# A change to a kernel

A Trainium2 kernel in Tile. Each change is traced through the code before it is run; then its result is given, and at the end why.

## The inputs

From the reference program:

~~~python
D_MODEL = 1024
BATCH = 1
SEQ = 1024
DEPTH = 1
N_MIXERS = 2
POOL_EXPAND = 2
D_POOL = POOL_EXPAND * D_MODEL
POOL_WINDOWS = (2, 4, 8, 16)
N_POOL_GROUPS = len(POOL_WINDOWS)
POOL_GROUP = D_POOL // N_POOL_GROUPS
HEAD_DIM = 64
N_HEADS = D_MODEL // HEAD_DIM
N_KV = 4
HPG = N_HEADS // N_KV
D_ATT = N_HEADS * HEAD_DIM
D_KV = N_KV * HEAD_DIM
N_BRANCH = 3
CMP_BLOCK = 32
CMP_STRIDE = 16
CMP_HIDDEN = 4 * HEAD_DIM
SEL_BLOCK = 64
SEL_TOPN = 8
WINDOW = 256
Q_BLOCK = 64
NSA_SPLITS = (D_ATT, D_KV, D_KV, D_KV, D_KV, D_KV, D_KV, D_ATT, N_BRANCH * N_HEADS)
NSA_VALUE_SLOTS = (2, 4, 6)
D_NSA_IN = sum(NSA_SPLITS)
N_POOL_LAYERS = (DEPTH + N_MIXERS - 1) // N_MIXERS
N_NSA_LAYERS = DEPTH // N_MIXERS
DN_ALPHA = (2.0 * DEPTH) ** 0.25
DN_BETA = (8.0 * DEPTH) ** -0.25
LN_EPS = 1e-5
NEG_INF = -1e30
FORCE_SCORE = 1e9
DEPTH_2 = 2
GRID_W = 64
CTX_LEN = 256
N_HEADS_2 = D_MODEL // HEAD_DIM
A_KV_HEADS = 4
A_GROUPS = N_HEADS_2 // A_KV_HEADS
A_WINDOW = 128
A_BLOCK = 128
def setup_inputs(seed=0):
    out = dict(first_inputs(seed))
    for name, value in second_inputs(seed + 1).items():
        if name != "x":
            out[name + "_2"] = value
    return out
def setup_inputs(seed=0):
    import zlib
    import numpy as np
    out = dict(_drawn_inputs(seed))
    spreads = {}
    factors = {'ln_b': 2.734,
     'pool_scale': 79.561,
     'b_ada_2': 8.0,
     'a_sink_2': 44.691,
     'b_rel_bias_2': 4.474,
     'ctx_2': 2.864}
    for name, (base, spread) in spreads.items():
        noise = np.random.default_rng([zlib.crc32(name.encode()), seed]).standard_normal(out[name].shape)
        drawn = base * np.exp(spread * noise) if base else spread * noise
        out[name] = __import__('jax').numpy.asarray(drawn.astype(out[name].dtype))
    for name, factor in factors.items():
        out[name] = (out[name] * factor).astype(out[name].dtype)
    return out
~~~

## The kernel

This version passes the check below. Parts that the changes do not touch are left out, as marked.

~~~python
import itertools
from contextlib import ExitStack
import numpy as np
import concourse.bass as bass
import concourse.tile as tile
from concourse import mybir
F32 = mybir.dt.float32
F32R = mybir.dt.float32r
AF = mybir.ActivationFunctionType
OP = mybir.AluOpType
PSUM = bass.MemoryType.PSUM
DRAM = bass.MemoryType.DRAM
P = 128
D = 1024
S = 1024
C = 256
KT = D // P
HD = 64
H = 16
KV = 4
WINDOWS = (2, 4, 8, 16)
EPS = 1e-5
ALPHA1 = 2.0 ** 0.25
ALPHA2 = 4.0 ** 0.25
NEG = -1e30
HALO = 16
BT_LEN = 489
SPILLED = 8
P_SLOTS = 21
CTX_RATE = 0.7
GROUPS = ((0, 3), (3, 6), (6, 8))
R_GA, R_BA, R_GATEA, R_SCA, R_SHCA, R_GATECA, R_GB, R_BB, R_GATEB, R_GCB, R_BCB = range(11)
def f32(ap):
    return ap.bitcast(F32)
def pump(gen, n):
    for _ in range(n):
        if next(gen, StopIteration) is StopIteration:
            return
def chain(*gens):
    for g in gens:
        yield from g
def mix(a, b, n):
    live = [a, b]
    while live:
        for g, k in ((a, n), (b, 1)):
            for _ in range(k):
                if g in live and next(g, StopIteration) is StopIteration:
                    live.remove(g)
        yield
def drive(main, fill, rate):
    due = 0.0
    for _ in main:
        due += rate
        while due >= 1.0:
            due -= 1.0
            if next(fill, StopIteration) is StopIteration:
                rate = due = 0.0
class Kernel:
    def __init__(self, ctx, tc, io, dbg=None):
        self.ctx, self.tc, self.nc, self.io = ctx, tc, tc.nc, io
        self.dbg = dbg or {}
    def pool(self, stack, name, bufs=1, space=None):
        kw = {} if space is None else {"space": space}
        return stack.enter_context(
            self.tc.tile_pool(name=name, bufs=bufs, reuse_waits="tile", **kw)
        )
    def mm(self, out, lhsT, rhs, start, stop):
        self.nc.tensor.matmul(out, lhsT, rhs, start=start, stop=stop)
    def split(self, hi, lo, src, lo_eng):
        self.nc.scalar.copy(hi, src)
        lo_eng.tensor_tensor(lo, src, f32(hi), op=OP.subtract)
    def load_w(self, src):
        nc = self.nc
        raw = self.wp.tile([P, 512], F32, name="w_raw", tag="wr")
        nc.sync.dma_start(raw, src)
        hi = self.wp.tile([P, 512], F32R, name="w_hi", tag="wh")
        lo = self.wp.tile([P, 512], F32R, name="w_lo", tag="wl")
        self.split(hi, lo, raw, next(self.lo_eng))
        return hi, lo
    def mm3(self, outs, wh, wl, first, last):
        for ps, xh, _ in outs:
            self.mm(ps, wh, xh, first, False)
        for ps, _, xl in outs:
            self.mm(ps, wh, xl, False, False)
        for ps, xh, _ in outs:
            self.mm(ps, wl, xh, False, last)
    def proj(self, w, outs, nk=KT):
        for half in range(nk // 4):
            hi, lo = self.load_w(w[:, half * 512:(half + 1) * 512])
            for k in range(4):
                kt = half * 4 + k
                sl = slice(k * P, (k + 1) * P)
                self.mm3([(ps, xh(kt), xl(kt)) for ps, xh, xl in outs],
                         hi[:, sl], lo[:, sl], kt == 0, kt == nk - 1)
                yield
    def u_slices(self, c0, c1):
        return (lambda kt: self.UH[:, kt, c0:c1]), (lambda kt: self.UL[:, kt, c0:c1])
    def proj_seq(self, w, psum_tile, done):
        ws = [self.load_w(w[:, h * 512:(h + 1) * 512]) for h in range(2)]
        for c in range(2):
            ps = psum_tile()
            xh, xl = self.u_slices(c * 512, (c + 1) * 512)
            for kt in range(KT):
                hi, lo = ws[kt // 4]
                sl = slice((kt % 4) * P, (kt % 4 + 1) * P)
                self.mm3([(ps, xh(kt), xl(kt))], hi[:, sl], lo[:, sl], kt == 0, kt == KT - 1)
                yield
            done(c, ps)
            yield
    def row(self, pool, src, name, **kw):
        t = pool.tile([P, D], F32, name=name, **kw)
        self.nc.sync.dma_start(t, src.partition_broadcast(P))
        return t
    def transpose_split(self, src, trp, hi_of, lo_of, tag="tr"):
        nc = self.nc
        for b in range(2):
            pt = trp.tile([P, 4, P], F32, name="tr", tag=tag)
            for j in range(4):
                k = 4 * b + j
                nc.tensor.transpose(pt[:, j, :], src[:, k * P:(k + 1) * P], self.ident)
            hi = hi_of(b)
            nc.scalar.copy(hi, pt)
            nc.vector.tensor_tensor(lo_of(b), pt, f32(hi), op=OP.subtract)
    def normalise(self, r, out):
        nc, sm = self.nc, self.small
        st = sm.tile([P, 2, 6], F32, name="bn_st", tag="bn_st")
        for b in range(2):
            nc.vector.bn_stats(st[:, b, :], r[:, b * 512:(b + 1) * 512])
        mv = sm.tile([P, 4], F32, name="bn_mv", tag="bn_mv")
        nc.vector.bn_aggr(mv[:, 0:2], st)
        nc.vector.tensor_scalar(mv[:, 2:3], mv[:, 1:2], EPS, None, op0=OP.add)
        nc.gpsimd.tensor_tensor(mv[:, 2:3], mv[:, 2:3], self.mhalf, op=OP.pow)
        nc.vector.scalar_tensor_tensor(mv[:, 3:4], mv[:, 0:1], -1.0, mv[:, 2:3], op0=OP.mult, op1=OP.mult)
        nc.scalar.activation(out, r, AF.Identity, bias=mv[:, 3:4], scale=mv[:, 2:3])
    def silu2(self, out, z):
        nc = self.nc
        nc.scalar.activation(out, z, AF.Tanh, scale=0.5)
        nc.vector.scalar_tensor_tensor(out, out, 1.0, z, op0=OP.add, op1=OP.mult)
    def setup(self):
        nc, io, ctx = self.nc, self.io, self.ctx
        cp = self.cp = self.pool(ctx, "const")
        self.small = self.pool(ctx, "small", 4)
        self.up = self.pool(ctx, "u")
        self.wp = self.pool(ctx, "w", 4)
        self.dram = self.pool(ctx, "scratch", space=DRAM)
        self.ident = cp.tile([P, P], F32, name="ident")
        nc.sync.dma_start(self.ident, io["ident"])
        self.mhalf = cp.tile([P, 1], F32, name="mhalf")
        nc.vector.memset(self.mhalf, -0.5)
        self.ones = cp.tile([P, 2], F32R, name="ones")
        nc.vector.memset(f32(self.ones), 1.0)
        self.negsink = cp.tile([P, H], F32, name="negsink")
        nc.sync.dma_start(self.negsink, io["sink"].partition_broadcast(P))
        nc.vector.tensor_scalar(self.negsink, self.negsink, -1.0, None, op0=OP.mult)
        self.hscale = cp.tile([P, 16], F32, name="hscale")
        nc.sync.dma_start(self.hscale, io["pool_scale"])
        nc.vector.tensor_scalar(self.hscale, self.hscale, 0.5, None, op0=OP.mult)
        self.cinv = cp.tile([P, 16], F32, name="cinv")
        nc.sync.dma_start(self.cinv, io["cinv"])
        cc = cp.tile([P, 16], F32, name="cc")
        nc.sync.dma_start(cc, io["cvec"])
        self.sc = cp.tile([P, 16], F32, name="sc")
        self.silu2(self.sc, cc)
        nc.vector.tensor_scalar(self.sc, self.sc, 0.5, None, op0=OP.mult)
        d = self.dram
        self.rows = d.tile([11, D], F32, name="rows")
        self.x1s = d.tile([S, D], F32, name="x1s")
        self.hs = d.tile([S, D], F32, name="hs")
        self.kca = d.tile([KV, P, 768], F32, name="kca")
        self.kcb = d.tile([H, P, 768], F32, name="kcb")
        self.gsp = d.tile([SPILLED, P, S], F32, name="gsp")
        self.osp = d.tile([2, KT, 2, P, S], F32, name="osp")
    def new_u(self):
        self.UH = self.up.tile([P, KT, S], F32R, name="UH", tag="UH")
        self.UL = self.up.tile([P, KT, S], F32R, name="UL", tag="UL")
    def ada(self, layer, sp, ax):
        nc, io = self.nc, self.io
        got = {}
        for part in range(3):
            who = (0, 1) if layer == 0 or part < 2 else (0,)
            acc = [sp.tile([P, D], F32, name=f"acc{w}", tag="s") for w in who]
            for kt in range(KT):
                raw = sp.tile([P, D], F32, name="ada_w", tag="s")
                nc.sync.dma_start(raw, io["w_ada"][layer, part, kt])
                for w in who:
                    col = self.sc[:, w * 8 + kt:w * 8 + kt + 1]
                    if kt == 0:
                        nc.vector.tensor_scalar(acc[w], raw, col, None, op0=OP.mult)
                    else:
                        nc.vector.scalar_tensor_tensor(acc[w], raw, col, acc[w], op0=OP.mult, op1=OP.add)
                yield
            brow = sp.tile([1, D], F32, name="brow", tag="s")
            nc.sync.dma_start(brow, io["b_ada"][layer, part:part + 1, :])
            for w in who:
                res = sp.tile([1, D], F32, name=f"ada{part}{w}", tag="s")
                for b in range(2):
                    hl = sp.tile([P, 2, 512], F32R, name="ada_hl", tag="s")
                    a = acc[w][:, b * 512:(b + 1) * 512]
                    self.split(hl[:, 0, :], hl[:, 1, :], a, nc.gpsimd)
                    ps = ax.tile([P, 512], F32, name="ada_ps", tag="ax")
                    self.mm(ps[0:2, :], self.ones, hl[:, 0, :], True, False)
                    self.mm(ps[0:2, :], self.ones, hl[:, 1, :], False, True)
                    nc.vector.scalar_tensor_tensor(
                        res[:, b * 512:(b + 1) * 512], ps[0:1, :], 1.0 if part == 1 else 0.0,
                        brow[:, b * 512:(b + 1) * 512], op0=OP.add, op1=OP.add)
                got[part, w] = res
                yield
            if part == 1:
                for w in who:
                    sh, s1 = got.pop((0, w)), got.pop((1, w))
                    if layer == 0 and w == 1:
                        nc.sync.dma_start(self.rows[R_SCA:R_SCA + 1], s1)
                        nc.sync.dma_start(self.rows[R_SHCA:R_SHCA + 1], sh)
                        continue
                    g = sp.tile([1, D], F32, name="ada_g", tag="s")
                    b_ = sp.tile([1, D], F32, name="ada_b", tag="s")
                    ln = 2 if layer == 0 else 0
                    nc.sync.dma_start(g, io["lng"][ln:ln + 1])
                    nc.sync.dma_start(b_, io["lnb"][ln:ln + 1])
                    nc.gpsimd.tensor_tensor(g, g, s1, op=OP.mult)
                    nc.gpsimd.tensor_tensor(b_, b_, s1, op=OP.mult)
                    nc.gpsimd.tensor_tensor(b_, b_, sh, op=OP.add)
                    rg, rb = {(0, 0): (R_GA, R_BA), (1, 0): (R_GB, R_BB), (1, 1): (R_GCB, R_BCB)}[layer, w]
                    nc.sync.dma_start(self.rows[rg:rg + 1], g)
                    nc.sync.dma_start(self.rows[rb:rb + 1], b_)
                yield
            if part == 2:
                for w in who:
                    r = {(0, 0): R_GATEA, (0, 1): R_GATECA, (1, 0): R_GATEB}[layer, w]
                    nc.sync.dma_start(self.rows[r:r + 1], got.pop((2, w)))
                yield
    def load_x(self):
        nc, io = self.nc, self.io
        for kt in range(KT):
            for b in range(2):
                raw = self.wp.tile([P, 512], F32, name="x_raw", tag="wr")
                sl = slice(b * 512, (b + 1) * 512)
                nc.sync.dma_start(raw, io["xT"][kt * P:(kt + 1) * P, sl])
                self.split(self.UH[:, kt, sl], self.UL[:, kt, sl], raw, nc.vector)
    def both(self, pj):
        ps = [pj.tile([P, 512], F32, name="pj", tag="pj") for _ in range(2)]
        outs = [(ps[c],) + self.u_slices(c * 512, (c + 1) * 512) for c in range(2)]
        return ps, outs
    def pool_u(self, g, ct, sp, pu, pj):
        nc = self.nc
        w = WINDOWS[g]
        ps, outs = self.both(pj)
        yield from self.proj(self.io["w_in"][g * 4 + ct], outs)
        N = HALO + S
        u = pu.tile([P, N], F32, name="pool_u", tag="pu")
# ... lines 251 to 254 left out
        bufs = [pu.tile([P, N], F32, name=f"pool_s{i}", tag="pu") for i in range(2)]
# ... lines 256 to 263 left out
        ed = self.small.tile([P, 16], F32, name="edge", tag="edge")
        nc.vector.tensor_tensor(ed[:, :e], cur[:, HALO:HALO + e], self.cinv[:, :e], op=OP.mult)
        nc.vector.tensor_tensor(m[:, :e], ed[:, :e], u[:, HALO:HALO + e], op=OP.subtract)
        mh = sp.tile([P, S], F32R, name="m_hi", tag="s")
        ml = sp.tile([P, S], F32R, name="m_lo", tag="s")
        self.split(mh, ml, m, nc.gpsimd)
        return mh, ml
    def pool_group(self, g, sp, pu, pj):
        nc, io = self.nc, self.io
        ms = []
        for ct in range(4):
            ms.append((yield from self.pool_u(g, ct, sp, pu, pj)))
        for ct in range(4):
            ps, outs = self.both(pj)
            yield from self.proj(io["w_in"][16 + g * 4 + ct], outs)
            z = pu.tile([P, HALO + S], F32, name="pool_z", tag="pu")
            for c in range(2):
                self.silu2(z[:, c * 512:(c + 1) * 512], ps[c])
            ps = [pj.tile([P, 512], F32, name="pj", tag="pj") for _ in range(2)]
            outs = [(ps[c], (lambda kt, c=c: ms[kt][0][:, c * 512:(c + 1) * 512]),
                     (lambda kt, c=c: ms[kt][1][:, c * 512:(c + 1) * 512])) for c in range(2)]
            yield from self.proj(io["w_grp"][g * 4 + ct], outs, nk=4)
            col = g * 4 + ct
            gt = sp.tile([P, S], F32, name=f"gT{col}", tag="s")
            for c in range(2):
                sl = slice(c * 512, (c + 1) * 512)
                nc.vector.scalar_tensor_tensor(gt[:, sl], ps[c], self.hscale[:, col:col + 1], z[:, sl],
                                               op0=OP.mult, op1=OP.mult)
            if col < SPILLED:
                nc.sync.dma_start(self.gsp[col], gt)
            self.gT.append(gt)
    def pool_out(self, ps, sp, pu):
        nc, io = self.nc, self.io
        rg, rb = (self.row(sp, io[n][2], f"row_{n}", tag="s") for n in ("lng", "lnb"))
        rga, rba = (self.row(sp, self.rows[i], f"row{i}", tag="s") for i in (R_GA, R_BA))
        self.new_u()
        for t0, t1 in GROUPS:
            n = t1 - t0
            acc = [ps.tile([P, D], F32, name="acc", tag="acc", bufs=3) for _ in range(n)]
            order = list(range(SPILLED, 16)) + list(range(SPILLED))
            for kt in order:
                gs = pu.tile([P, 2, 384], F32R, name="gs", tag="pu")
                if kt < SPILLED:
                    g = sp.tile([P, 512], F32, name="g_in", tag="h", bufs=8)[:, :n * P]
# ... lines 308 to 319 left out
            for t in range(n):
                tok = slice((t0 + t) * P, (t0 + t + 1) * P)
                x = sp.tile([P, D], F32, name="x_tok", tag="s")
# ... lines 323 to 325 left out
                x1 = sp.tile([P, D], F32, name="x1", tag="s")
# ... lines 327 to 329 left out
                nc.vector.tensor_tensor(x, x, rga, op=OP.mult)
                nc.vector.tensor_tensor(x, x, rba, op=OP.add)
                self.transpose_split(x, ps, lambda b: self.UH[:, 4 * b:4 * b + 4, tok],
                                     lambda b: self.UL[:, 4 * b:4 * b + 4, tok])
    def ctx_path(self, sp, cj, ax):
        nc, io = self.nc, self.io
        small = self.small
        half = lambda name: [sp.tile([P, 4, C], F32R, name=f"{name}{b}", tag="s") for b in range(2)]
        def turned(x, h, l, t):
            cols = slice(t * P, (t + 1) * P)
            self.transpose_split(x, ax, lambda b: h[b][:, :, cols], lambda b: l[b][:, :, cols], tag="ax")
        sc, sh = (self.row(sp, self.rows[i], f"ctx_row{i}", tag="s") for i in (R_SCA, R_SHCA))
        uh, ul = half("uch"), half("ucl")
        for t in range(2):
            x = sp.tile([P, D], F32, name="ctx_tok", tag="s")
# ... lines 345 to 349 left out
        def cproj(w):
            ps = cj.tile([P, 512], F32, name="cj", tag="cj")
            yield from self.proj(w, [(ps[:, :C], lambda kt: uh[kt // 4][:, kt % 4, :],
                                      lambda kt: ul[kt // 4][:, kt % 4, :])])
            return ps[:, :C]
        def keys_values(wk, wv, name):
            kc = [sp.tile([P, 768], F32R, name=f"{name}{j}", tag="s") for j in range(4)]
            for t in range(2):
                ps = yield from cproj(wk[t])
                for e in range(2):
                    self.dup_keys(kc[2 * t + e][:, 0:C], kc[2 * t + e][:, C:2 * C], ps, e)
            ws = [self.load_w(wv[:, h * 512:(h + 1) * 512]) for h in range(4)]
            for t in range(2):
                ps = cj.tile([P, 512], F32, name="cj", tag="cj")[:, :C]
                cols = slice(t * P, (t + 1) * P)
                yield from self.values(ws, lambda kt: (uh[kt // 4][:, kt % 4, cols], ul[kt // 4][:, kt % 4, cols]), ps)
                for j in range(4):
                    o = kc[j][:, 512 + t * P:512 + (t + 1) * P]
                    src = ps[:, j * HD:(j + 1) * HD]
                    self.split(o[:, 0:HD], o[:, HD:P], src, nc.vector)
            return kc
        kc = yield from keys_values(io["a_k"], io["a_v"], "kc")
        for j in range(KV):
            nc.sync.dma_start(self.kca[j], f32(kc[j]))
        oc = [sp.tile([P, 4, C], F32, name=f"oc{b}", tag="s") for b in range(2)]
        def qproj(hp):
            ps = yield from cproj(io["a_q"][hp])
            q = sp.tile([P, 2, C], F32R, name="qc", tag="h", bufs=8)
            for e in range(2):
                a, b = e * HD, (1 - e) * HD
                self.split(q[a:a + HD, e, :], q[b:b + HD, e, :], ps[a:a + HD, :], nc.vector)
            return q
        q = yield from qproj(0)
        for hp in range(KT):
# ... lines 384 to 386 left out
            for i in range(2):
                s = ax.tile([P, 2, C], F32, name="sc", tag="ax")
# ... lines 389 to 392 left out
                st = small.tile([P, 8], F32, name="cst", tag="cst")
# ... lines 394 to 397 left out
                p = sp.tile([P, 2, C], F32, name="pc", tag="h", bufs=8)
# ... lines 399 to 409 left out
            sg = sp.tile([P, C], F32, name="sgc", tag="h", bufs=8)
# ... lines 411 to 413 left out
            for i in range(2):
                p = units[i]
                pt = ax.tile([P, 2, 2, P], F32, name="ptc", tag="ax")
# ... lines 417 to 419 left out
                hl = sp.tile([P, 2, 2, 256], F32R, name="ptc_hl", tag="s")
                src = pt.rearrange("p k j q -> p k (j q)")
                self.split(hl[:, 0], hl[:, 1], src, nc.vector)
                o = ax.tile([P, 256], F32, name="oc_ps", tag="ax")
# ... lines 424 to 427 left out
                tmp = small.tile([HD, 256], F32, name="otmp", tag="otmp", bufs=2)
# ... lines 429 to 438 left out
        ys = [sp.tile([P, D], F32, name="ctx_y", tag="s") for _ in range(2)]
        for c in range(2):
            sl = slice(c * 512, (c + 1) * 512)
            acc = [ax.tile([P, 512], F32, name="acc_c", tag="ax") for _ in range(2)]
            for kt in range(KT):
                wh, wl = self.load_w(io["a_out"][kt, :, sl])
# ... lines 445 to 452 left out
        rg, rb = (self.row(sp, self.rows[i], f"ctx_row{i}", tag="s") for i in (R_GCB, R_BCB))
        uh, ul = half("ubh"), half("ubl")
        for t in range(2):
            x = sp.tile([P, D], F32, name="ctx_tok", tag="s")
# ... lines 457 to 463 left out
        for h in range(4):
            kc = yield from keys_values(io["b_k"][2 * h:2 * h + 2], io["b_v"][h], "kcb")
            for j in range(4):
                nc.sync.dma_start(self.kcb[h * 4 + j], f32(kc[j]))
    def dup_keys(self, hi, lo, src, e):
        nc = self.nc
        a, b = e * HD, (1 - e) * HD
        nc.scalar.copy(hi[a:a + HD, :], src[a:a + HD, :])
        nc.scalar.copy(hi[b:b + HD, :], src[a:a + HD, :])
        nc.vector.tensor_tensor(lo[a:a + HD, :], src[a:a + HD, :], f32(hi[a:a + HD, :]), op=OP.subtract)
        nc.vector.tensor_tensor(lo[b:b + HD, :], src[a:a + HD, :], f32(hi[a:a + HD, :]), op=OP.subtract)
    def values(self, ws, x_of, ps):
        for kt in range(KT):
            hi, lo = ws[kt // 2]
            sl = slice((kt % 2) * 256, (kt % 2 + 1) * 256)
            xh, xl = x_of(kt)
            self.mm(ps, xh, hi[:, sl], kt == 0, False)
            self.mm(ps, xh, lo[:, sl], False, False)
            self.mm(ps, xl, hi[:, sl], False, kt == KT - 1)
            if kt % 2:
                yield
    def rope(self, c, ps, out, rp):
        nc = self.nc
        sl = slice(c * 512, (c + 1) * 512)
        x = rp.tile([P, 512], F32, name="rp_x", tag="rp")
        nc.scalar.copy(x, ps)
        xs = rp.tile([P, 512], F32, name="rp_s", tag="rp")
        for qd in range(4):
            o = (qd ^ 1) * 32
            nc.sync.dma_start(xs[o:o + 32, :], x[qd * 32:(qd + 1) * 32, :])
        nc.vector.tensor_tensor(out, ps, self.cos[:, sl], op=OP.mult)
        nc.gpsimd.tensor_tensor(xs, xs, self.sin[:, sl], op=OP.mult)
        nc.gpsimd.tensor_tensor(out, out, xs, op=OP.add)
    def scores(self, q, blocks, kc, kh, kl, mask, ctx_first, init, st, j, ps, lp, scale):
        nc = self.nc
        b0, b1 = blocks
        W = (b1 - b0) * P
        n = W + C
        s = ps.tile([P, D], F32, name="s", tag="s", bufs=2)
# ... lines 503 to 512 left out
        sp = lp.tile([P, 642], F32, name="sp", tag="sp", bufs=self.sp_bufs)
# ... lines 514 to 525 left out
    def attend(self, weights, v_of, ps, lp):
        nc = self.nc
        (w0, o0), (w1, o1) = weights
        at = [{k: i for i, k in enumerate(o)} for o in (o0, o1)]
# ... lines 530 to 532 left out
        banks, cols = [[]], 0
# ... lines 534 to 541 left out
        for bank in banks:
            pt = ps.tile([P, 512], F32, name="pt", tag="pt", bufs=self.pt_bufs)
# ... lines 544 to 551 left out
            hl = lp.tile([P, 2, 512], F32R, name="pt_hl", tag="pth", bufs=self.pth_bufs)
# ... lines 553 to 555 left out
        o = ps.tile([P, 256], F32, name="o", tag="o", bufs=1)
        for i, (k, j0, j1, hl, c0) in enumerate(parts):
# ... lines 558 to 562 left out
        tmp = self.small.tile([HD, 256], F32, name="otmp", tag="otmp", bufs=2)
        nc.scalar.copy(tmp, o[HD:P, :])
        return o, tmp
    def a_unit(self, hp, i, qs, kh, kl, kc, vt, ot, ps, lp):
# ... lines 567 to 569 left out
        st = self.small.tile([P, 6], F32, name="ast", tag="ast")
# ... lines 571 to 581 left out
    def spill_o(self, layer, hp, ot, lp):
        nc = self.nc
        for c in range(2):
            sl = slice(c * 512, (c + 1) * 512)
            hi = lp.tile([P, 512], F32R, name="o_hi", tag="og", bufs=2)
            lo = lp.tile([P, 512], F32R, name="o_lo", tag="og", bufs=2)
            self.split(hi, lo, ot[:, sl], nc.gpsimd)
            nc.sync.dma_start(self.osp[layer, hp, 0][:, sl], f32(hi))
            nc.sync.dma_start(self.osp[layer, hp, 1][:, sl], f32(lo))
    def layer_a(self, ps, lp):
        nc, io = self.nc, self.io
        self.pt_bufs, self.pth_bufs, self.sp_bufs = 2, 3, 4
        self.cos = lp.tile([P, S], F32, name="cos", tag="cos")
        self.sin = lp.tile([P, S], F32, name="sin", tag="sin")
        self.maska = lp.tile([P, 640], F32, name="maska", tag="maska")
        self.mask7 = lp.tile([P, 512], F32, name="mask7", tag="mask7")
        for t in ("cos", "sin", "maska", "mask7"):
            nc.sync.dma_start(getattr(self, t), io[t])
        vt = lp.tile([P, 8, KV, P], F32R, name="vt", tag="vt")
        pj = lambda: ps.tile([P, 512], F32, name="pj", tag="pj", bufs=1)
        wide = lambda: ps.tile([P, D], F32, name="s", tag="s", bufs=2)[:, 0:512]
        kr, kcs, kk = {}, {}, {}
        def k_job(t, tile_of):
            r = lp.tile([P, S], F32, name="k_r", tag="kr", bufs=1)
            yield from self.proj_seq(io["a_k"][t], tile_of,
                                     lambda c, x: self.rope(c, x, r[:, c * 512:(c + 1) * 512], lp_rp))
            kr[t] = r
        def kv_job(j):
            kh = lp.tile([P, S], F32R, name="kh", tag="k", bufs=4)
            kl = lp.tile([P, S], F32R, name="kl", tag="k", bufs=4)
            kc = lp.tile([P, 768], F32R, name="kc", tag="kc", bufs=2)
            nc.sync.dma_start(f32(kc), self.kca[j])
            for c in range(2):
                sl = slice(c * 512, (c + 1) * 512)
                self.dup_keys(kh[:, sl], kl[:, sl], kr[j // 2][:, sl], j % 2)
                yield
            kk[j] = (kh, kl, kc)
        def q_job(hp, tile_of):
            q = [lp.tile([P, S], F32R, name=f"q{e}", tag="q", bufs=4) for e in range(2)]
            def done(c, x):
                r = lp.tile([P, 512], F32, name="q_r", tag="rp", bufs=3)
                self.rope(c, x, r, lp_rp)
                sl = slice(c * 512, (c + 1) * 512)
                for e in range(2):
                    a, b = e * HD, (1 - e) * HD
                    self.split(q[e][a:a + HD, sl], q[e][b:b + HD, sl], r[a:a + HD, :], nc.gpsimd)
            yield from self.proj_seq(io["a_q"][hp], tile_of, done)
            qq[hp] = q
        def g_job(hp):
            gg[hp] = []
            def done(c, x):
                sg = lp.tile([P, 512], F32, name="sg", tag="sg", bufs=2)
                self.silu2(sg, x)
                gg[hp].append(sg)
            yield from self.proj_seq(io["a_g"][hp], pj, done)
        class RP:
            tile = staticmethod(lambda shape, dt, name, tag: lp.tile(shape, dt, name=name, tag=tag, bufs=3))
# ... lines 639 to 642 left out
        ws = [self.load_w(io["a_v"][:, h * 512:(h + 1) * 512]) for h in range(4)]
# ... lines 644 to 651 left out
        for hp in range(KT):
# ... lines 653 to 660 left out
            ot = lp.tile([P, S], F32, name="ot", tag="ot", bufs=2)
# ... lines 662 to 671 left out
    def strip_rows(self, t, s):
        return t.rearrange("(r s c) d -> s r c d", r=16, s=8)[s]
    def out_a(self, ps, lp):
        nc, io = self.nc, self.io
        rg, rb = (self.row(lp, io[n][0], f"row_{n}", tag="rows", bufs=5) for n in ("lng", "lnb"))
        gate, rgb, rbb = (self.row(lp, self.rows[i], f"row{i}", tag="rows", bufs=5) for i in (R_GATEA, R_GB, R_BB))
        oh, ol = [], []
        for kt in range(KT):
            for lst, e in ((oh, 0), (ol, 1)):
                t = lp.tile([P, S], F32R, name=f"o{e}_{kt}", tag="o", bufs=16)
# ... lines 682 to 684 left out
        for t0, t1 in GROUPS:
            n = t1 - t0
            acc = [ps.tile([P, D], F32, name="acc", tag="acc", bufs=3) for _ in range(n)]
# ... lines 688 to 696 left out
            for t in range(n):
                s = t0 + t
                tok = slice(s * P, (s + 1) * P)
                x = lp.tile([P, D], F32, name="res", tag="ln", bufs=5)
                nc.sync.dma_start(x, self.strip_rows(self.x1s, s))
                y = lp.tile([P, D], F32, name="y", tag="ln", bufs=5)
# ... lines 703 to 712 left out
    def b_unit(self, h, u, hb, em, kc, vt, ot, ps, lp):
# ... lines 714 to 717 left out
        st = self.small.tile([P, 6], F32, name="ast", tag="ast")
# ... lines 719 to 727 left out
    def layer_b(self, ps, lp):
        nc, io = self.nc, self.io
        self.pt_bufs, self.pth_bufs, self.sp_bufs = 2, 3, 4
        hb, ems = [], []
        maskb = lp.tile([P, 640], F32, name="maskb", tag="maskb")
        nc.sync.dma_start(maskb, io["maskb"])
        for e in range(2):
            hb.append([lp.tile([P, S], F32R, name=f"{n}{e}", tag=f"{n}{e}") for n in ("q", "kh", "kl")])
            em = [lp.tile([P, 640], F32, name=f"e_int{e}", tag=f"e_int{e}"),
                  lp.tile([P, 768], F32, name=f"e_edge{e}", tag=f"e_edge{e}")]
# ... lines 738 to 740 left out
        pj = lambda: ps.tile([P, 512], F32, name="pj", tag="pj", bufs=1)
        wide = lambda: ps.tile([P, D], F32, name="s", tag="s", bufs=2)[:, 0:512]
        stg, gg, vv, heads = {}, {}, {}, {}
        def stage_job(p, tile_of):
            t = {}
            stg[p] = t
            for n, scale in (("q", 0.125), ("k", 1.0)):
                t[n] = lp.tile([P, S], F32, name=f"{n}_st", tag="stg", bufs=2)
                def done(c, x, n=n, scale=scale):
                    nc.scalar.activation(t[n][:, c * 512:(c + 1) * 512], x, AF.Copy, scale=scale)
                yield from self.proj_seq(io[f"b_{n}"][p], tile_of, done)
        def head_job(h):
# ... lines 753 to 756 left out
            kc = lp.tile([P, 768], F32R, name="kc", tag="kc", bufs=2)
            nc.sync.dma_start(f32(kc), self.kcb[h])
            bt = lp.tile([P, BT_LEN], F32, name="bt", tag="bt", bufs=1)
# ... lines 760 to 775 left out
        def g_job(p):
            gg[p] = []
            def done(c, x):
                sg = lp.tile([P, 512], F32, name="sg", tag="sg", bufs=2)
                self.silu2(sg, x)
                gg[p].append(sg)
            yield from self.proj_seq(io["b_g"][p], pj, done)
        def v_job(ch, tile_of):
            t = [lp.tile([P, 8, 2, P], F32R, name="vt", tag="vt", bufs=3) for _ in range(2)]
# ... lines 785 to 797 left out
        for p in range(KT):
# ... lines 799 to 805 left out
            ot = lp.tile([P, S], F32, name="ot", tag="ot", bufs=2)
# ... lines 807 to 823 left out
    def out_b(self, ps, lp):
        nc, io = self.nc, self.io
        rg, rb = (self.row(lp, io[n][1], f"row_{n}", tag="rows", bufs=3) for n in ("lng", "lnb"))
        gate = self.row(lp, self.rows[R_GATEB], "row_gate", tag="rows", bufs=3)
        self.new_u()
        for kt in range(KT):
            nc.sync.dma_start(f32(self.UH)[:, kt, :], self.osp[1, kt, 0])
            nc.sync.dma_start(f32(self.UL)[:, kt, :], self.osp[1, kt, 1])
        wh = lp.tile([P, KT, D], F32R, name="bo_hi", tag="bo_hi")
        wl = lp.tile([P, KT, D], F32R, name="bo_lo", tag="bo_lo")
        for kt in range(KT):
            for c in range(2):
                sl = slice(c * 512, (c + 1) * 512)
                raw = self.wp.tile([P, 512], F32, name="w_raw", tag="wr")
# ... lines 838 to 840 left out
        for s in range(8):
            tok = slice(s * P, (s + 1) * P)
            acc = ps.tile([P, D], F32, name="acc", tag="acc", bufs=3)
# ... lines 844 to 850 left out
            x = lp.tile([P, D], F32, name="res", tag="ln", bufs=4)
            nc.sync.dma_start(x, self.hs[tok, :])
            y = lp.tile([P, D], F32, name="y", tag="ln", bufs=4)
# ... lines 854 to 859 left out
    def run(self):
        nc, io = self.nc, self.io
        self.lo_eng = itertools.cycle((nc.gpsimd, nc.vector))
        self.setup()
        with ExitStack() as st:
            sp = self.pool(st, "p_s", P_SLOTS)
            pu = self.pool(st, "p_u", 3)
            with ExitStack() as st2:
                pj = self.pool(st2, "ps_pj", 4, PSUM)
                ax = self.pool(st2, "ps_ax", 3, PSUM)
                cj = self.pool(st2, "ps_cj", 1, PSUM)
                self.gT = []
                self.new_u()
                self.load_x()
                drive(self.pool_group(0, sp, pu, pj), self.ada(0, sp, ax), 0.5)
                fill = mix(self.ctx_path(sp, cj, ax), self.ada(1, sp, ax), 4)
                for g in range(1, 4):
                    drive(self.pool_group(g, sp, pu, pj), fill, CTX_RATE)
                for _ in fill:
                    pass
            with ExitStack() as st2:
                self.pool_out(self.pool(st2, "ps_out", 2, PSUM), sp, pu)
        for part in (self.layer_a, self.out_a, self.layer_b, self.out_b):
# ... lines 883 to 887 left out
def pack_cm(w):
    k, n = w.shape
    return w.reshape(k // P, P, n // P, P).transpose(2, 1, 0, 3).reshape(n // P, P, k)
def pack_tm(w):
    k, n = w.shape
    return w.reshape(k // P, P, n).transpose(1, 0, 2).reshape(P, (k // P) * n)
def constants():
# ... lines 895 to 899 left out
    out["cos"] = np.tile(np.cos(ang), (4, 1)).astype(np.float32)
# ... lines 901 to 908 left out
    rows = np.where((r >= rs) & (r < rs + 8), 0.0, NEG)[:, None, None, :, None]
    c, k = np.arange(8)[:, None, None], np.arange(24).reshape(3, 8)
    cols = np.where((k >= c) & (k < c + 16), 0.0, NEG)[None, :, :, None, :]
    full = np.broadcast_to(np.minimum(rows, cols), (16, 8, 3, 16, 8)).reshape(P, 384)
    rows = np.broadcast_to(rows, (16, 8, 2, 16, 8)).reshape(P, 256)
    out["maskb"] = np.concatenate([full, rows], 1).astype(np.float32)
    return out
def layouts(i):
# ... lines 917 to 920 left out
    bq, bk, bv, bg = np.split(b, 4, axis=1)
    bias = np.pad(i["b_rel_bias_2"][0].reshape(H, 465), ((0, 0), (8 * 31, 8 * 31)))
    cols = lambda x, n: x.reshape(n, P).T
    out = {
        "x": i["x"][0], "xT": i["x"][0].T, "ctx": i["ctx_2"][0],
        "cvec": np.concatenate([cols(i["c_2"][0], 8), cols(i["c_ctx_2"], 8)], 1),
        "w_ada": i["w_ada_2"].reshape(2, KT, P, 3, D).transpose(0, 3, 1, 2, 4),
        "b_ada": i["b_ada_2"].reshape(2, 3, D),
        "lng": np.concatenate([i["ln_g_2"], i["ln_g"]], 0), "lnb": np.concatenate([i["ln_b_2"], i["ln_b"]], 0),
        "w_in": pack_cm(i["pool_w_in"][0]),
        "w_grp": np.concatenate([pack_cm(w) for w in i["pool_w_grp"][0]], 0),
        "pool_scale": cols(i["pool_scale"][0], 16),
        "w_out": i["pool_w_out"][0].reshape(16, P, D),
# ... lines 934 to 942 left out
def build(nc, arrays, out_ap, dbg=None):
    io = {n: nc.dram_tensor(f"in_{n}", a.shape, F32, kind="ExternalInput").ap() for n, a in arrays.items()}
    io["out"] = out_ap
    with ExitStack() as ctx:
        tc = ctx.enter_context(tile.TileContext(nc, schedule_with_timeline_sim=True))
        with ExitStack() as inner:
            Kernel(inner, tc, io, dbg).run()
def kernel(**inputs):
    import concourse.bacc as bacc
    from concourse.bass_utils import run_bass_kernel_spmd
    arrays = layouts({n: np.asarray(a) for n, a in inputs.items()})
    nc = bacc.Bacc("TRN2", target_bir_lowering=False, num_devices=1)
    out = nc.dram_tensor("out_dram", (S, D), F32, kind="ExternalOutput").ap()
    build(nc, arrays, out)
    r = run_bass_kernel_spmd(nc, [{f"in_{n}": a for n, a in arrays.items()}], core_ids=[0])
    return r.results[0]["out_dram"].reshape(1, S, D)
~~~

## The check

Each version is built for the chip and then run in the instruction-level simulator with its race detector on. The run must end, and the outputs must be finite and agree with the reference within bounds. A version can fail by a data race, a semaphore race, a deadlock, NaN or inf, wrong values, a read of memory that it has not written, or a refusal by the build. The simulator fills memory that was never written with NaN and refuses most reads of bytes that still belong to an earlier tile. Tile gives a tile its slot at its first write; tiles of one tag take their slots in the order in which the code first writes them, while other ready work may be reordered; a deadlock over slots is found when the kernel is built.

## Change 1, to the kernel above

~~~diff
--- before.py
+++ after.py
@@ -26,7 +26,8 @@
 HALO = 16
 BT_LEN = 489
 SPILLED = 8
-P_SLOTS = 21
+P_SLOTS = 18
+CW_BUFS = 2
 CTX_RATE = 0.7
 GROUPS = ((0, 3), (3, 6), (6, 8))
 R_GA, R_BA, R_GATEA, R_SCA, R_SHCA, R_GATECA, R_GB, R_BB, R_GATEB, R_GCB, R_BCB = range(11)
@@ -69,12 +70,13 @@
     def split(self, hi, lo, src, lo_eng):
         self.nc.scalar.copy(hi, src)
         lo_eng.tensor_tensor(lo, src, f32(hi), op=OP.subtract)
-    def load_w(self, src):
-        nc = self.nc
-        raw = self.wp.tile([P, 512], F32, name="w_raw", tag="wr")
+    def load_w(self, src, pool=None):
+        nc = self.nc
+        pool = pool or self.wp
+        raw = pool.tile([P, 512], F32, name="w_raw", tag="wr")
         nc.sync.dma_start(raw, src)
-        hi = self.wp.tile([P, 512], F32R, name="w_hi", tag="wh")
-        lo = self.wp.tile([P, 512], F32R, name="w_lo", tag="wl")
+        hi = pool.tile([P, 512], F32R, name="w_hi", tag="wh")
+        lo = pool.tile([P, 512], F32R, name="w_lo", tag="wl")
         self.split(hi, lo, raw, next(self.lo_eng))
         return hi, lo
     def mm3(self, outs, wh, wl, first, last):
@@ -84,9 +86,9 @@
             self.mm(ps, wh, xl, False, False)
         for ps, xh, _ in outs:
             self.mm(ps, wl, xh, False, last)
-    def proj(self, w, outs, nk=KT):
+    def proj(self, w, outs, nk=KT, pool=None):
         for half in range(nk // 4):
-            hi, lo = self.load_w(w[:, half * 512:(half + 1) * 512])
+            hi, lo = self.load_w(w[:, half * 512:(half + 1) * 512], pool)
             for k in range(4):
                 kt = half * 4 + k
                 sl = slice(k * P, (k + 1) * P)
@@ -147,8 +149,8 @@
         nc.sync.dma_start(self.ident, io["ident"])
         self.mhalf = cp.tile([P, 1], F32, name="mhalf")
         nc.vector.memset(self.mhalf, -0.5)
-        self.ones = cp.tile([P, 2], F32R, name="ones")
-        nc.vector.memset(f32(self.ones), 1.0)
+        self.ones = cp.tile([P, 1], F32, name="ones")
+        nc.vector.memset(self.ones, 1.0)
         self.negsink = cp.tile([P, H], F32, name="negsink")
         nc.sync.dma_start(self.negsink, io["sink"].partition_broadcast(P))
         nc.vector.tensor_scalar(self.negsink, self.negsink, -1.0, None, op0=OP.mult)
@@ -175,6 +177,16 @@
         self.UL = self.up.tile([P, KT, S], F32R, name="UL", tag="UL")
     def ada(self, layer, sp, ax):
         nc, io = self.nc, self.io
+        mul = lambda o, x, y: nc.gpsimd.tensor_tensor(o, x, y, op=OP.mult)
+        add = lambda o, x, y: nc.gpsimd.tensor_tensor(o, x, y, op=OP.add)
+        col = lambda i: self.vecs[:, i * 8:(i + 1) * 8]
+        r = lambda i: self.mods[:, i * 8:(i + 1) * 8]
+        def put(i, n):
+            t = ax.tile([P, 512], F32, name="mod_t", tag="ax")[0:8 * n, 0:P]
+            nc.tensor.transpose(t, self.mods[:, i * 8:(i + n) * 8], self.ident)
+            o = self.pm.tile([16, P], F32, name="mod_o", tag="mod_o", bufs=2)[0:8 * n, :]
+            nc.scalar.copy(o, t)
+            nc.sync.dma_start(self.rows[i:i + n].rearrange("r (k p) -> (r k) p", p=P), o)
         got = {}
         for part in range(3):
             who = (0, 1) if layer == 0 or part < 2 else (0,)
@@ -183,60 +195,46 @@
                 raw = sp.tile([P, D], F32, name="ada_w", tag="s")
                 nc.sync.dma_start(raw, io["w_ada"][layer, part, kt])
                 for w in who:
-                    col = self.sc[:, w * 8 + kt:w * 8 + kt + 1]
+                    c = self.sc[:, w * 8 + kt:w * 8 + kt + 1]
                     if kt == 0:
-                        nc.vector.tensor_scalar(acc[w], raw, col, None, op0=OP.mult)
+                        nc.vector.tensor_scalar(acc[w], raw, c, None, op0=OP.mult)
                     else:
-                        nc.vector.scalar_tensor_tensor(acc[w], raw, col, acc[w], op0=OP.mult, op1=OP.add)
+                        nc.vector.scalar_tensor_tensor(acc[w], raw, c, acc[w], op0=OP.mult, op1=OP.add)
                 yield
-            brow = sp.tile([1, D], F32, name="brow", tag="s")
-            nc.sync.dma_start(brow, io["b_ada"][layer, part:part + 1, :])
             for w in who:
-                res = sp.tile([1, D], F32, name=f"ada{part}{w}", tag="s")
-                for b in range(2):
-                    hl = sp.tile([P, 2, 512], F32R, name="ada_hl", tag="s")
-                    a = acc[w][:, b * 512:(b + 1) * 512]
-                    self.split(hl[:, 0, :], hl[:, 1, :], a, nc.gpsimd)
-                    ps = ax.tile([P, 512], F32, name="ada_ps", tag="ax")
-                    self.mm(ps[0:2, :], self.ones, hl[:, 0, :], True, False)
-                    self.mm(ps[0:2, :], self.ones, hl[:, 1, :], False, True)
-                    nc.vector.scalar_tensor_tensor(
-                        res[:, b * 512:(b + 1) * 512], ps[0:1, :], 1.0 if part == 1 else 0.0,
-                        brow[:, b * 512:(b + 1) * 512], op0=OP.add, op1=OP.add)
-                got[part, w] = res
+                ps = ax.tile([P, 512], F32, name="ada_ps", tag="ax")
+                for k in range(KT):
+                    self.mm(ps[:, k:k + 1], acc[w][:, k * P:(k + 1) * P], self.ones, True, True)
+                if part == 2:
+                    res = r({(0, 0): R_GATEA, (0, 1): R_GATECA, (1, 0): R_GATEB}[layer, w])
+                else:
+                    res = got[part, w] = self.pm.tile([P, 8], F32, name=f"ada{part}{w}", tag=f"ada{part}{w}")
+                nc.vector.scalar_tensor_tensor(res, ps[:, 0:8], 1.0 if part == 1 else 0.0, col(layer * 3 + part),
+                                               op0=OP.add, op1=OP.add)
+                if part == 2:
+                    put({(0, 0): R_GATEA, (0, 1): R_GATECA, (1, 0): R_GATEB}[layer, w], 1)
+                if part == 1:
+                    sh, s1 = got[0, w], got[1, w]
+                    if layer == 0 and w == 1:
+                        nc.gpsimd.tensor_copy(r(R_SCA), s1)
+                        nc.gpsimd.tensor_copy(r(R_SHCA), sh)
+                        put(R_SCA, 2)
+                    else:
+                        ln = 2 if layer == 0 else 0
+                        rg = {(0, 0): R_GA, (1, 0): R_GB, (1, 1): R_GCB}[layer, w]
+                        mul(r(rg), col(6 + ln), s1)
+                        mul(r(rg + 1), col(9 + ln), s1)
+                        add(r(rg + 1), r(rg + 1), sh)
+                        put(rg, 2)
                 yield
-            if part == 1:
-                for w in who:
-                    sh, s1 = got.pop((0, w)), got.pop((1, w))
-                    if layer == 0 and w == 1:
-                        nc.sync.dma_start(self.rows[R_SCA:R_SCA + 1], s1)
-                        nc.sync.dma_start(self.rows[R_SHCA:R_SHCA + 1], sh)
-                        continue
-                    g = sp.tile([1, D], F32, name="ada_g", tag="s")
-                    b_ = sp.tile([1, D], F32, name="ada_b", tag="s")
-                    ln = 2 if layer == 0 else 0
-                    nc.sync.dma_start(g, io["lng"][ln:ln + 1])
-                    nc.sync.dma_start(b_, io["lnb"][ln:ln + 1])
-                    nc.gpsimd.tensor_tensor(g, g, s1, op=OP.mult)
-                    nc.gpsimd.tensor_tensor(b_, b_, s1, op=OP.mult)
-                    nc.gpsimd.tensor_tensor(b_, b_, sh, op=OP.add)
-                    rg, rb = {(0, 0): (R_GA, R_BA), (1, 0): (R_GB, R_BB), (1, 1): (R_GCB, R_BCB)}[layer, w]
-                    nc.sync.dma_start(self.rows[rg:rg + 1], g)
-                    nc.sync.dma_start(self.rows[rb:rb + 1], b_)
-                yield
-            if part == 2:
-                for w in who:
-                    r = {(0, 0): R_GATEA, (0, 1): R_GATECA, (1, 0): R_GATEB}[layer, w]
-                    nc.sync.dma_start(self.rows[r:r + 1], got.pop((2, w)))
-                yield
-    def load_x(self):
+    def load_x(self, sp):
         nc, io = self.nc, self.io
         for kt in range(KT):
+            raw = sp.tile([P, S], F32, name="x_raw", tag="s")
+            nc.sync.dma_start(raw, io["xT"][kt * P:(kt + 1) * P, :])
             for b in range(2):
-                raw = self.wp.tile([P, 512], F32, name="x_raw", tag="wr")
                 sl = slice(b * 512, (b + 1) * 512)
-                nc.sync.dma_start(raw, io["xT"][kt * P:(kt + 1) * P, sl])
-                self.split(self.UH[:, kt, sl], self.UL[:, kt, sl], raw, nc.vector)
+                self.split(self.UH[:, kt, sl], self.UL[:, kt, sl], raw[:, sl], nc.vector if b else nc.gpsimd)
     def both(self, pj):
         ps = [pj.tile([P, 512], F32, name="pj", tag="pj") for _ in range(2)]
         outs = [(ps[c],) + self.u_slices(c * 512, (c + 1) * 512) for c in range(2)]
@@ -331,7 +329,7 @@
                 nc.vector.tensor_tensor(x, x, rba, op=OP.add)
                 self.transpose_split(x, ps, lambda b: self.UH[:, 4 * b:4 * b + 4, tok],
                                      lambda b: self.UL[:, 4 * b:4 * b + 4, tok])
-    def ctx_path(self, sp, cj, ax):
+    def ctx_path(self, sp, cj, ax, cw):
         nc, io = self.nc, self.io
         small = self.small
         half = lambda name: [sp.tile([P, 4, C], F32R, name=f"{name}{b}", tag="s") for b in range(2)]
@@ -350,7 +348,7 @@
         def cproj(w):
             ps = cj.tile([P, 512], F32, name="cj", tag="cj")
             yield from self.proj(w, [(ps[:, :C], lambda kt: uh[kt // 4][:, kt % 4, :],
-                                      lambda kt: ul[kt // 4][:, kt % 4, :])])
+                                      lambda kt: ul[kt // 4][:, kt % 4, :])], pool=cw)
             return ps[:, :C]
         def keys_values(wk, wv, name):
             kc = [sp.tile([P, 768], F32R, name=f"{name}{j}", tag="s") for j in range(4)]
@@ -358,14 +356,17 @@
                 ps = yield from cproj(wk[t])
                 for e in range(2):
                     self.dup_keys(kc[2 * t + e][:, 0:C], kc[2 * t + e][:, C:2 * C], ps, e)
-            ws = [self.load_w(wv[:, h * 512:(h + 1) * 512]) for h in range(4)]
+            ps = [pool.tile([P, 512], F32, name="v_ps", tag=tag)[:, :C] for pool, tag in ((cj, "cj"), (ax, "ax"))]
+            for h in range(4):
+                w = self.load_w(wv[:, h * 512:(h + 1) * 512], cw)
+                for t in range(2):
+                    cols = slice(t * P, (t + 1) * P)
+                    self.values_part(h, w, lambda kt: (uh[kt // 4][:, kt % 4, cols], ul[kt // 4][:, kt % 4, cols]), ps[t])
+                yield
             for t in range(2):
-                ps = cj.tile([P, 512], F32, name="cj", tag="cj")[:, :C]
-                cols = slice(t * P, (t + 1) * P)
-                yield from self.values(ws, lambda kt: (uh[kt // 4][:, kt % 4, cols], ul[kt // 4][:, kt % 4, cols]), ps)
                 for j in range(4):
                     o = kc[j][:, 512 + t * P:512 + (t + 1) * P]
-                    src = ps[:, j * HD:(j + 1) * HD]
+                    src = ps[t][:, j * HD:(j + 1) * HD]
                     self.split(o[:, 0:HD], o[:, HD:P], src, nc.vector)
             return kc
         kc = yield from keys_values(io["a_k"], io["a_v"], "kc")
@@ -441,7 +442,7 @@
             sl = slice(c * 512, (c + 1) * 512)
             acc = [ax.tile([P, 512], F32, name="acc_c", tag="ax") for _ in range(2)]
             for kt in range(KT):
-                wh, wl = self.load_w(io["a_out"][kt, :, sl])
+                wh, wl = self.load_w(io["a_out"][kt, :, sl], cw)
                 for t in range(2):
                     gh, gl = (a[kt // 4][:, kt % 4, t * P:(t + 1) * P] for a in (oh, ol))
                     self.mm(acc[t], gh, wh, kt == 0, False)
@@ -473,15 +474,17 @@
         nc.vector.tensor_tensor(lo[a:a + HD, :], src[a:a + HD, :], f32(hi[a:a + HD, :]), op=OP.subtract)
         nc.vector.tensor_tensor(lo[b:b + HD, :], src[a:a + HD, :], f32(hi[a:a + HD, :]), op=OP.subtract)
     def values(self, ws, x_of, ps):
-        for kt in range(KT):
-            hi, lo = ws[kt // 2]
+        for part, w in enumerate(ws):
+            self.values_part(part, w, x_of, ps)
+            yield
+    def values_part(self, part, w, x_of, ps):
+        hi, lo = w
+        for kt in (2 * part, 2 * part + 1):
             sl = slice((kt % 2) * 256, (kt % 2 + 1) * 256)
             xh, xl = x_of(kt)
             self.mm(ps, xh, hi[:, sl], kt == 0, False)
             self.mm(ps, xh, lo[:, sl], False, False)
             self.mm(ps, xl, hi[:, sl], False, kt == KT - 1)
-            if kt % 2:
-                yield
     def rope(self, c, ps, out, rp):
         nc = self.nc
         sl = slice(c * 512, (c + 1) * 512)
@@ -864,15 +867,20 @@
         with ExitStack() as st:
             sp = self.pool(st, "p_s", P_SLOTS)
             pu = self.pool(st, "p_u", 3)
+            cw = self.pool(st, "p_cw", CW_BUFS)
+            self.pm = self.pool(st, "p_m")
+            self.vecs = self.pm.tile([P, 96], F32, name="vecs")
+            nc.sync.dma_start(self.vecs, io["vecs"])
+            self.mods = self.pm.tile([P, 88], F32, name="mods")
             with ExitStack() as st2:
                 pj = self.pool(st2, "ps_pj", 4, PSUM)
                 ax = self.pool(st2, "ps_ax", 3, PSUM)
                 cj = self.pool(st2, "ps_cj", 1, PSUM)
                 self.gT = []
                 self.new_u()
-                self.load_x()
+                self.load_x(sp)
                 drive(self.pool_group(0, sp, pu, pj), self.ada(0, sp, ax), 0.5)
-                fill = mix(self.ctx_path(sp, cj, ax), self.ada(1, sp, ax), 4)
+                fill = mix(self.ctx_path(sp, cj, ax, cw), self.ada(1, sp, ax), 4)
                 for g in range(1, 4):
                     drive(self.pool_group(g, sp, pu, pj), fill, CTX_RATE)
                 for _ in fill:
@@ -921,12 +929,13 @@
     bq, bk, bv, bg = np.split(b, 4, axis=1)
     bias = np.pad(i["b_rel_bias_2"][0].reshape(H, 465), ((0, 0), (8 * 31, 8 * 31)))
     cols = lambda x, n: x.reshape(n, P).T
+    lng, lnb = (np.concatenate([i[n + "_2"], i[n]], 0) for n in ("ln_g", "ln_b"))
     out = {
         "x": i["x"][0], "xT": i["x"][0].T, "ctx": i["ctx_2"][0],
         "cvec": np.concatenate([cols(i["c_2"][0], 8), cols(i["c_ctx_2"], 8)], 1),
         "w_ada": i["w_ada_2"].reshape(2, KT, P, 3, D).transpose(0, 3, 1, 2, 4),
-        "b_ada": i["b_ada_2"].reshape(2, 3, D),
-        "lng": np.concatenate([i["ln_g_2"], i["ln_g"]], 0), "lnb": np.concatenate([i["ln_b_2"], i["ln_b"]], 0),
+        "vecs": np.concatenate([cols(r, 8) for r in (*i["b_ada_2"].reshape(6, D), *lng, *lnb)], 1),
+        "lng": lng, "lnb": lnb,
         "w_in": pack_cm(i["pool_w_in"][0]),
         "w_grp": np.concatenate([pack_cm(w) for w in i["pool_w_grp"][0]], 0),
         "pool_scale": cols(i["pool_scale"][0], 16),
~~~

### Trace

1. The hunks, in order.
 - Constants: `P_SLOTS` 21→18 (tag "s", 4096 B a slot), `CW_BUFS` = 2.
 - `load_w`/`proj`: optional pool for "wr", "wh", "wl".
 - `ones`: [P,2] F32R → [P,1] F32.
 - `ada`: column layout, 128×8 per vector; tiles `vecs`, `mods`, `ada{part}{w}`, `mod_o`; PSUM tag "ax" for `ada_ps` and `mod_t`; writes `rows`.
 - `load_x`: raw rows move to "s"; low half on GpSimd or Vector.
 - `ctx_path`: weights from `cw`; values accumulate in two banks, one "cj" and one "ax".
 - `values` split into `values_part`.
 - `run`: pools `p_cw`, `p_m`. `layouts`: `vecs` replaces `b_ada`.

2. Column sums. `self.mm(ps[:, k:k + 1], acc[w][:, k * P:(k + 1) * P], self.ones, True, True)` has K=128, M=128, N=1, and both operands are F32 in SBUF. Output partition p, column k holds the sum over rows of acc column 128k+p. First k=0 covers columns 0..127, k=4 covers 512..639, k=7 covers 896..1023. Does the start flag at k=1 spoil column 0? The Trainium skill's PSUM page says first_mm clears the has_written bits of the bank and not its data. No column is accumulated again, so all eight survive.

3. Bias layout. `cols(r, 8)` puts r[128k+p] at [p,k], which matches `ps`. There are 6+3+3 = 12 vectors, 96 columns. `col(layer * 3 + part)` runs 0..5; `lng` rows are 6..8 and `lnb` rows 9..11. For layer 0, ln=2 gives 8 and 11; for layer 1, ln=0 gives 6 and 9. The old code used `lng[2]` and `lng[0]` likewise. `vecs` is loaded by DMA in `run` before `ada` starts.

4. Modulation. Old: g*s1, b*s1+sh. New: `mul(r(rg), col(6 + ln), s1)`, `mul(r(rg + 1), col(9 + ln), s1)`, then `add(..., sh)`. Rows are adjacent: R_GA,R_BA = 0,1; R_SCA,R_SHCA = 3,4; R_GB,R_BB = 6,7; R_GCB,R_BCB = 9,10. Gates are 2, 5, 8. The scale vector gets +1.0 only for part 1, as before. All GpSimd operands are SBUF; PSUM is read by Vector and Scalar only.

5. `put(i, n)`. The transpose of [128, 8n] gives [8n,128], partition 8r+k, element p. `rows[i:i + n].rearrange("r (k p) -> (r k) p", p=P)` has strides 1024 = 8·128 and 128, so it merges to one dim. Does `put` read unwritten `mods`? For n=2 both column blocks are written just before; for n=1 `res` is the block itself. Each of the 11 rows is written once: 0,1,3,4 then 2,5, then 6,7,9,10, then 8.

6. `ada(0)` has to have written its rows before `ctx_path` traces its reads. Yields are 10+10+10 = 30. Group 0 has 4·8 + 4·(8+4) = 80 yields at 0.5, giving 40 fill steps. It ends inside group 0.

7. PSUM "ax", three slots. In `keys_values` one ax bank is held over four yields. Meanwhile `ada(1)` may take `ada_ps`, then `mod_t`: three in all, and `ada_ps` has no later reader after `res`. The "cj" bank: the cproj result is read by `dup_keys` before the values tile is first written. `acc_c` holds two, leaving one for the rest. Pools total 4+3+1 = 8 banks.

8. Interleaved values groups. h=0: t=0 into cj with start at kt=0, t=1 into ax with start at kt=0; h=1,2 take kt 2..5; h=3 ends with stop at kt=7. Different banks, so neither start clears the other's bits. The lambda's `cols` is used at once. In `values`, part 0 takes kt 0,1 and part 3 takes kt 6,7, with a yield after each, equal to the old order.

9. `cw` with 2 slots. Can a load wait on itself? Each consumer finishes its hi/lo pair before loading the next: `proj` after four k, values after both t, `a_out` after one kt. One pair is live, and two fit. `wp` keeps its other users.

10. Slots of "s". Tiles that must be live together in program order may not exceed 18. Group 1: at main yield m, fill steps f = 0.7m, ctx yields 4f, ada yields f.
 - m=28, f≈19 (end of ada part 1): ms 6, acc 2, uh/ul 4, `kc` 3 if each serves two head pairs, `oc` 1. Sum 16, plus one transient.
 - m=33, f≈23 (ada part 2): ms 8, acc 1, uh/ul 4, and kc+oc together 4, since an `oc` half takes a slot at its first write. Sum 17, plus `ada_w` or `ptc_hl` = 18.
 - m≥44, ada(1) done after 29 yields: 8+8, plus `gT` and `ptc_hl` = 18.
 The attention lines and their yields are left out, so the per-pair pace is only estimated.

11. Check of that count on the old code at m=28: ms 6, ctx 8, ada about 7 (acc 2, brow 1, got 2, res 1, hl 1) = 21, which agrees with the old `P_SLOTS`. The new `ada` drops brow, res, hl, g and b from "s", which pays for the three slots.

12. Other phases of "s". Context output: ms 8, four split halves, ys 2, a row or two, gT 1: near 17, part left out. Last context part: ub 4 + kc 4 + ms 8 + gT 1 = 17. Group 3: ms 8 + gT 8 = 16, context long finished. `load_x` tiles are transient.

13. SBUF bytes per partition: u 65536, w 24576, s 73728, h 16384, pu 12480, cw 12288 = 204992. Const about 896; small about 2944 (bn_st 256, bn_mv 128, edge 256, cst 128, ast 128, otmp 2048); p_m 384+352+128+1024 = 1888. Total 210720 against about 212,800 (about 208 KiB): about 2,100 B spare. Hidden tiles in `small` could only be small ones.

14. `ones` has no printed reader besides `ada`. `ada00`..`ada11`, one slot each, are reused by layer 1 after layer 0's last readers in program order. `load_x` on GpSimd reads raw and UH in SBUF, and Tile orders it behind the Scalar copy.

15. Weighing. No fault of value, bank or order was found. The riskiest point is the 18 slots in group 1 near m=33, closed by the sum 17+1, in which `oc[1]` takes its slot only as an earlier `kc` is released; hidden lines leave some doubt of a deadlock. SBUF space comes second. The forecast is a pass.

Verdict before the run: it passes the check (chance of passing: 80 in 100).

### Result

The version passed the check.

## Why change 1 passed

A near version deadlocked:

~~~text
DeadlockException: Deadlock detected!
Tile w_hi_1313 (needed by I-1315, InstTensorCopy from kernel.py::71) is waiting for a slot of tag 'wh' of pool 'p_cw' (bufs=2); all of that tag's slots are held by w_hi_1301, w_hi_1307.
Tile w_raw_1446 (needed by I-1447, InstDMACopy from kernel.py::77) is waiting for a slot of tag 'wr' of pool 'p_cw' (bufs=2); all of that tag's slots are held by w_raw_1311, w_raw_1317.
Tile cj_1390 (needed by I-1391, InstMatmult from kernel.py::69) is waiting for a slot of tag 'cj' (without tag= or offset=, a tile's tag is its name) of pool 'ps_cj' (bufs=1); all of that tag's slots are held by cj_1323.
[cut]
~~~

From that version to this one:

~~~diff
--- before.py
+++ after.py
@@ -357,12 +357,15 @@
                 for e in range(2):
                     self.dup_keys(kc[2 * t + e][:, 0:C], kc[2 * t + e][:, C:2 * C], ps, e)
-            ws = [self.load_w(wv[:, h * 512:(h + 1) * 512], cw) for h in range(4)]
+            ps = [pool.tile([P, 512], F32, name="v_ps", tag=tag)[:, :C] for pool, tag in ((cj, "cj"), (ax, "ax"))]
+            for h in range(4):
+                w = self.load_w(wv[:, h * 512:(h + 1) * 512], cw)
+                for t in range(2):
+                    cols = slice(t * P, (t + 1) * P)
+                    self.values_part(h, w, lambda kt: (uh[kt // 4][:, kt % 4, cols], ul[kt // 4][:, kt % 4, cols]), ps[t])
+                yield
             for t in range(2):
-                ps = cj.tile([P, 512], F32, name="cj", tag="cj")[:, :C]
-                cols = slice(t * P, (t + 1) * P)
-                yield from self.values(ws, lambda kt: (uh[kt // 4][:, kt % 4, cols], ul[kt // 4][:, kt % 4, cols]), ps)
                 for j in range(4):
                     o = kc[j][:, 512 + t * P:512 + (t + 1) * P]
-                    src = ps[:, j * HD:(j + 1) * HD]
+                    src = ps[t][:, j * HD:(j + 1) * HD]
                     self.split(o[:, 0:HD], o[:, HD:P], src, nc.vector)
             return kc
@@ -472,6 +475,10 @@
         nc.vector.tensor_tensor(lo[b:b + HD, :], src[a:a + HD, :], f32(hi[a:a + HD, :]), op=OP.subtract)
     def values(self, ws, x_of, ps):
-        for kt in range(KT):
-            hi, lo = ws[kt // 2]
+        for part, w in enumerate(ws):
+            self.values_part(part, w, x_of, ps)
+            yield
+    def values_part(self, part, w, x_of, ps):
+        hi, lo = w
+        for kt in (2 * part, 2 * part + 1):
             sl = slice((kt % 2) * 256, (kt % 2 + 1) * 256)
             xh, xl = x_of(kt)
@@ -479,6 +486,4 @@
             self.mm(ps, xh, lo[:, sl], False, False)
             self.mm(ps, xl, hi[:, sl], False, kt == KT - 1)
-            if kt % 2:
-                yield
     def rope(self, c, ps, out, rp):
         nc = self.nc
~~~

The easiest place to break is the value projection of `keys_values`, which needs four weight pieces while `cw` has `CW_BUFS = 2` slots per tag. The near version loaded all four first (`ws = [self.load_w(..., cw) for h in range(4)]`) and ran t=0 over all of them, then t=1 over all of them again. Pieces 0 and 1 therefore had to stay until t=1, while t=0 needed piece 2 at kt=4. The message shows that: `w_hi_1313` waits for a `wh` slot of `p_cw` held by `w_hi_1301` and `w_hi_1307`. The waits on `wr` and on `cj_1390` are likely consequences of the stalled pieces.

This version loads one piece inside `for h in range(4)`, and `self.values_part(h, w, ..., ps[t])` uses it for both t at once. It has no reader after that, so at most one pair must be live. The price is two accumulators open together; they are separate tiles, one of tag "cj" and one of tag "ax", so neither start flag clears the other's bits. The skill's PSUM page limits that clearing to the bank and quadrants written. The slot rule comes from the message: a tile waits while all slots of its tag are held.

On a chip. No chip run of this version is shown, and a pass in the simulator leaves that open.

The trace in hindsight. The forecast was right. Step 9 decided it: each consumer finishes a hi/lo pair before the next load, so two `cw` slots suffice. Step 8 closed the two open groups. Step 15 ranked the 18 "s" slots as the main doubt; the near version's message shows a deadlock at `cw`, which step 9 had already closed for this version. Steps 10 to 12 rested on left-out attention and output lines and on an estimated pace; the pass settles that 18 slots build without a deadlock, though not those exact counts. It also settles that the space fits; the sum of 210720 B, about 2,100 B under about 212,800 B, recounts correctly from the printed tiles.

To carry over. When weight loads move to a pool with fewer slots, count how many loaded pieces still have a later reader when the next one is first written. If two passes reread a list longer than the slots, check that both uses are done per piece, with a separate PSUM bank for each open sum that has its own start flag on the same quadrants.
